# A change to a kernel

A Trainium2 kernel in raw Bass. Each change is traced through the code before it is run; then its result is given, and at the end why.

## The inputs

From the reference program:

~~~python
D_MODEL = 1024
BATCH = 1
SEQ = 256
DEPTH = 1
DEC_BATCH = 8
DEC_SEQ = 4
PAST_LEN = 2048
PAGE_SIZE = 128
D_MIX = D_MODEL
D_ATTN = D_MIX // 2
D_SSM = D_MIX - D_ATTN
HEAD_DIM = 64
N_HEADS = D_ATTN // HEAD_DIM
N_KV_HEADS = 2
GQA_GROUP = N_HEADS // N_KV_HEADS
WINDOW = 128
SSM_GROUP = 16
N_SSM_GROUPS = D_SSM // SSM_GROUP
SSM_STATE = 64
N_EXPERTS = 32
TOP_K = 4
D_FF = D_MODEL
SWIGLU_LIMIT = 7.0
SWIGLU_ALPHA = 1.702
MOE_BLOCK = 128
RMS_EPS = 1e-6
NEG_INF = -1e30
D_KV = N_KV_HEADS * HEAD_DIM
D_IN_PROJ = D_ATTN + 2 * D_KV + D_SSM
kernel_name = 'hymba_swa_sink_s5_moe_step'
~~~

The reference program's inputs, by name, type and shape:

~~~text
x_prompt: float32 [1, 256, 1024]
x_sample: float32 [8, 4, 1024]
cache_k: float32 [1, 8, 128, 2, 64]
cache_v: float32 [1, 8, 128, 2, 64]
state_ssm_re: float32 [1, 8, 32, 64]
state_ssm_im: float32 [1, 8, 32, 64]
norm_mix_g: float32 [1, 1024]
w_in: float32 [1, 1024, 1280]
q_norm_g: float32 [1, 64]
k_norm_g: float32 [1, 64]
attn_sinks: float32 [1, 8]
ssm_lambda_re: float32 [1, 32, 64]
ssm_lambda_im: float32 [1, 32, 64]
ssm_b_re: float32 [1, 32, 64, 16]
ssm_b_im: float32 [1, 32, 64, 16]
ssm_c_re: float32 [1, 32, 16, 64]
ssm_c_im: float32 [1, 32, 16, 64]
ssm_d: float32 [1, 32, 16]
ssm_log_dt: float32 [1, 32]
w_glu: float32 [1, 512, 1024]
b_glu: float32 [1, 1024]
attn_out_norm_g: float32 [1, 512]
ssm_out_norm_g: float32 [1, 512]
w_out: float32 [1, 1024, 1024]
norm_ffn_g: float32 [1, 1024]
w_router: float32 [1, 1024, 32]
b_router: float32 [1, 32]
w_gate_up: float32 [1, 32, 1024, 2048]
b_gate_up: float32 [1, 32, 2048]
w_down: float32 [1, 32, 1024, 1024]
b_down: float32 [1, 32, 1024]
~~~

## The kernel

This version passes the check below. Parts that the changes do not touch are left out, as marked.

~~~python
import numpy as np
import concourse.bass as bass
from concourse import mybir
F32 = mybir.dt.float32
I32 = mybir.dt.int32
U32 = mybir.dt.uint32
ALU = mybir.AluOpType
ACT = mybir.ActivationFunctionType
AX = mybir.AxisListType
P = 128
D = 1024
KT = D // P
NP, NB, NS = 256, 8, 4
NSAMP = NB * NS
# ... lines 15 to 18 left out
HD = 64
NG, SG, SS = 32, 16, 64
ST = NG * SS // P
NE, TOPK = 32, 4
SLOTS = 64
HALF = D // 2
MT = 96
# ... lines 26 to 31 left out
FEW = 32
# ... lines 33 to 44 left out
TT = ((0, P), (P, P), (2 * P, T - 2 * P))
# ... lines 46 to 59 left out
def build(nc, a):
# ... lines 61 to 68 left out
    GU, DN = 0, 65536
# ... lines 70 to 83 left out
    v_tok = sb("v_tok", [3, P], GU + 60672)
# ... lines 85 to 111 left out
    taps = sb("taps", [CT, P], o)
# ... lines 113 to 222 left out
    banks = nc.alloc_psum_tensor("banks", [P, 8 * 512], F32)
    pb = [banks[:, 512 * k:512 * k + 512] for k in range(8)]
# ... lines 225 to 227 left out
    def S(name):
        if name not in sems:
            sems[name] = nc.alloc_semaphore(name)
        return sems[name]
    x_in = [S(f"x_in{h}") for h in range(2)]
    for n in ("par_in cols_in b_in ones_in const_in c_in mask_in cache_in wglu_in wout_in "
              "w1_in late_in out_done "
              "xsq_ready xg_ready sum_ready ms_ready r_mix_ready u_proj un_ready u_ready proj_done proj_free "
              "sq_ready qk_sum vs_ready rq_ready qk_ready v_ready v_turned v_tok_ready "
              "par_dve par_act w1c_ready v_zero_ready v_power bt_turned bt_ready k_ready kd_ready tz_ready "
              "mag4_ready r_scan_ready x_ready x_free hin_ready hlast_ready "
              "y_done y_ready ysq_ready y_poly tanh_ready gelu_ready "
              "score_ready score_used neg_ready exp_done sum_inv p_ready pt_turned pt_ready pv_ready a_part_ready "
              "asq_ready asum_ready qs_ready av_ready ar_ready cleared outA_done xmid_ready "
# ... lines 242 to 289 left out
    def first_gu(sp, x, rows):
        for r in rows:
# ... lines 292 to 322 left out
            x = [expert_at(k, i * 2 + (k + 2)) for k in range(2)]
            dn(x[0], i * 2, 0)
            gu(x[0], i * 2 + 1)
            dn(x[1], i * 2 + 1, 1)
            gu(x[1], i * 2 + 2)
        x = [expert_at(k, NE - 2 + k) for k in range(2)]
        dn(x[0], NE - 4, 0)
        gu(x[0], NE - 3)
        gu(x[1], NE - 2)
        for h in range(2):
            sp.wait_ge(S("dn_used"), (NE - 3) * 4 + 2 * (h + 1))
            if h == 0:
                load_dn(sp, x[1], 0, 1)
        src = a["w_dn"][bass.ds(x[1], 1), 2:4].rearrange("o c p k f -> (o c p k) f").rearrange("(p i) f -> p i f", i=4)
        sp.dma_start(dn_ring[3][:, 0:2], src[:, 0:2]).then_inc(dn_in[3], 16)
        sp.dma_start(dn_ring[3][:, 2:4], src[:, 2:4]).then_inc(S("dn_last"), 16)
    LAST_PARTS = ((0, 3, False), (2, 1, True), (1, 2, True), (3, 0, True))
    def last_pair(c, banks_at):
        return xT[:, c::4], pair[banks_at].rearrange("p (h f) -> p h f", h=2)[:, :, 0:T]
    def vsq(c):
        return (p1, p2)[c // 2][:, c % 2]
    def v_glu(x, c):
        return g_rot[c % 2][:, x]
    def toeplitz_block(sp, j, tau):
        n = P - 32 * tau
        sp.dma_start(Tz[32 * tau:32 * tau + 32].rearrange("p (q j) c -> p q j c", j=4)[:, :, j, 32 * tau:],
                     taps[32 * j:32 * j + 32, :, 0:n]).then_inc(S("tz_ready"), 16)
    def y_piece(copy, j, t, *how):
        rows = slice(32 * t, 32 * t + 32)
        copy(yT[32 * j:32 * j + 32, :, t:T:L], pb[j][rows, 0:CT * NC].rearrange("p (q c) -> p q c", q=CT), *how).then_inc(
            S("y_ready"), 1)
    def gelu_tmp(c):
        return qT[:, c]
    def gelu_square(act, c):
        if c == 0:
            act.wait_ge(S("y_ready"), 16)
        nc.scalar.activation(gelu_tmp(c), yT[:, c], ACT.Square).then_inc(S("ysq_ready"), 1)
    def gelu_tanh(act, c):
        act.wait_ge(S("y_poly"), c + 1)
# ... lines 362 to 367 stand in the diff
            sp.dma_start(xT[:, 4 * h:4 * h + 4, :], a["xT"][:, 4 * h:4 * h + 4, :]).then_inc(x_in[h], 16)
        for c in range(CT):
            sp.dma_start(w_in[:, c], a["w_in"][:, c]).then_inc(wu_in[c], 16)
        for c in range(3):
            sp.dma_start(w_in[:, 4 + 2 * c:6 + 2 * c], a["w_in"][:, 4 + 2 * c:6 + 2 * c]).then_inc(wq_in[c], 16)
        sp.dma_start(cacheK[:], a["cacheK"]).then_inc(S("cache_in"), 16)
        sp.dma_start(cacheV[:], a["cacheV"]).then_inc(S("cache_in"), 16)
        sp.dma_start(w_r[:], a["w_r"]).then_inc(S("late_in"), 16)
        sp.dma_start(b_gu[:], a["b_gu"]).then_inc(S("late_in"), 16)
        sp.dma_start(b_dn[:], a["b_dn"]).then_inc(S("late_in"), 16)
        for d in range(L):
            tau = L - 1 - d
            sp.wait_ge(S("w1c_ready"), d + 1)
            if d == 0:
                sp.wait_ge(S("cleared"), 2)
            for j in range(4):
                for h in range(2):
                    sp.dma_start(W1[32 * tau + SG * h:32 * tau + SG * h + SG, j, :, :, SS * h:SS * h + SS],
                                 W1c[32 * j + SG * h:32 * j + SG * h + SG, d]).then_inc(S("w1_in"), 16)
        sp.wait_ge(S("v_zero_ready"), 6)
        sp.dma_start(mask_p[:], a["mask_p"]).then_inc(S("mask_in"), 16)
        sp.dma_start(mask_s[:], a["mask_s"]).then_inc(S("mask_in"), 16)
        sp.dma_start(w_out[:], a["w_out"][:, 0:CT]).then_inc(S("wout_in"), 16)
        sp.wait_ge(S("qk_ready"), 2)
        sp.wait_ge(S("v_tok_ready"), 3)
        sp.wait_ge(S("v_ready"), 1)
        sp.dma_start(a["new_k"][:], kT[:, P:T]).then_inc(S("out_done"), 16)
        sp.dma_start(a["new_v"][:], vT[:, P:T]).then_inc(S("out_done"), 16)
        sp.wait_ge(S("cache_in"), 32)
        sp.dma_start(a["roll_k"][:], cacheK[:, :, NS:WIN]).then_inc(S("out_done"), 16)
        sp.dma_start(a["roll_v"][:], cacheV[NS:WIN]).then_inc(S("out_done"), 16)
        sp.wait_ge(S("kd_ready"), 2)
        sp.wait_ge(S("cleared"), 4)
        for j in range(4):
            for tau in range(4):
                toeplitz_block(sp, j, tau)
        sp.wait_ge(S("x_ready"), 2)
        sp.dma_start(w_glu[:], a["w_glu"]).then_inc(S("wglu_in"), 16)
        sp.wait_ge(S("asum_ready"), 1)
        first_gu(sp, 0, range(0, 5))
        sp.wait_ge(S("y_done"), 4)
        sp.wait_ge(S("hlast_ready"), 2)
# ... lines 410 to 435 left out
        for k, c in enumerate((0, 2, 1, 3)):
# ... lines 437 to 442 left out
    def _(pe):
# ... lines 444 to 483 left out
        def inputs(half):
            if half == 0:
# ... lines 486 to 490 left out
            for n in range(8):
                t = 8 * half + n
# ... lines 493 to 497 left out
        def kernels():
            pe.wait_ge(S("v_tok_ready"), 3)
# ... lines 500 to 507 left out
            last.then_inc(S("k_ready"), 1)
# ... lines 509 to 516 left out
        def busy(bank, src, n):
            for _ in range(n):
                mm(pb[bank][:, 0:src.shape[1]], ident[:], src, True, True)
        def score(n):
            kind, kv, part = SCORES[n]
            bank = pb[5 + n % 2]
            if n >= 2:
                pe.wait_ge(S("score_used"), n - 1)
            elif n == 0:
                pe.wait_ge(S("proj_free"), 5)
                pe.wait_ge(S("qk_ready"), 2)
            else:
                pe.wait_ge(S("v_ready"), 1)
            rows = slice(HD * kv, HD * kv + HD)
            if kind == "p0":
                for i in range(4):
                    last = mm(bank[:, i * P:(i + 1) * P], qT[rows, i, 0:P], kT[rows, 0:P], True, True)
            elif kind == "p1":
                for i in range(2):
                    last = mm(bank[:, i * 2 * P:(i + 1) * 2 * P], qT[rows, 2 * part + i, P:2 * P], kT[rows, 0:2 * P],
                              True, True)
            elif kind == "s":
                pe.wait_ge(S("qs_ready"), 1)
                pe.wait_ge(S("cache_in"), 32)
                last = mm(bank[:], q_s[rows], cacheK[rows, 4 * part:4 * part + 4, :], True, True)
            else:
                last = mm(bank[:, 0:NSAMP], q_s[rows], kT[rows, NP:T], True, True)
            last.then_inc(S("score_ready"), 1)
        def turn(n):
            kind, kv, part = TURNS[n]
            bank = pb[5 + n % 2]
            if n < 2:
                pe.wait_ge(S("score_used"), 12)
            else:
                pe.wait_ge(S("pt_ready"), n - 1)
            pe.wait_ge(S("p_ready"), {"p0": 1, "p1": 2, "s": 3 + kv, "n": 3 + kv}[kind])
            for i in range(1 if kind == "n" else 4):
                if kind == "p0":
                    src = s_p0[:, 4 * kv + i]
                elif kind == "p1":
                    src = s_p1[:, 4 * kv + i, part * P:(part + 1) * P]
                elif kind == "s":
                    src = s_s[:, kv, (4 * part + i) * WIN:(4 * part + i + 1) * WIN]
                else:
                    src = s_s[:, kv, NB * WIN:]
                m = src.shape[1]
# ... lines 563 to 572 stand in the diff
                at = [PT_AT[k] * P for k, u in enumerate(TURNS) if u[1] == kv]
                if n == 0:
                    last = mm(out, v_tok[:, 0, d], pT[:, at[0]:at[0] + 512], True, True, tile_position=(0, HD * kv))
                elif n == 1:
                    for b in range(2):
                        last = mm(out, v_tok[:, b, d], pT[:, at[1 + b]:at[1 + b] + 512], b == 0, b == 1,
                                  tile_position=(0, HD * kv))
                else:
                    pe.wait_ge(S("cache_in"), 32)
                    for b in range(NB):
                        f = at[3 + b // 4] + (b % 4) * P
                        mm(out[:, 0:P], cacheV[:, b, d], pT[:, f:f + P], b == 0, False, tile_position=(0, HD * kv))
                    last = mm(out[:, 0:P], v_tok[0:NSAMP, 2, d], pT[0:NSAMP, at[5]:at[5] + P], False, True,
                              tile_position=(0, HD * kv))
            last.then_inc(S("pv_ready"), 1)
        def turn_gate_bias():
            pe.wait_ge(S("late_in"), 48)
            pe.wait_ge(S("un_ready"), CT)
            src = b_gu[:].rearrange("p (g b k) -> p b g k", b=2, k=2)
            dst = pb[0].rearrange("p (g i k) -> p i g k", i=2, k=2)
            for i in range(2):
                for b in range(2):
                    last = mm(dst[HD * b:HD * b + HD, i], ident[:, i:P:2], src[:, b], True, True,
                              tile_position=(0, HD * b))
            last.then_inc(S("bias_turned"), 1)
        turn_b(0)
        turn_gate_bias()
        for n in range(6):
            score(n)
        pe.wait_ge(S("vs_ready"), 5)
        for t, (f, n) in enumerate(TT):
            pe.transpose(pb[7][0:n, t * P:(t + 1) * P], vT[:, f:f + n], ident[:]).then_inc(S("v_turned"), 1)
        turn_b(1)
        for n in range(6, 12):
            score(n)
        inputs(0)
        kernels()
# ... lines 610 to 619 stand in the diff
            for k in range(CT):
                last = mm(pb[4 + m % 4][:, 0:T], w_out[:, k, m * P:(m + 1) * P], aT[:, k], k == 0, k == CT - 1)
            last.then_inc(S("outA_done"), 1)
        pe.wait_ge(S("wout_in"), 16)
# ... lines 624 to 629 stand in the diff
        outputs(0)
        pe.wait_ge(S("asq_ready"), 4)
        mm(pb[3][:, 0:T], ones[:], sq_a[:, 0], True, True).then_inc(S("asum_ready"), 1)
        outputs(1)
# ... lines 634 to 640 stand in the diff
            m = n // 2 + CT * (n % 2)
            if n >= 4:
                pe.wait_ge(S("ga_ready" if n % 2 == 0 else "th_glu"), n // 2 - 1)
            for k in range(CT):
                if n == 0:
                    pe.wait_ge(S("gelu_ready"), k + 1)
                last = mm(pb[n % 4][:, 0:T], w_glu[:, k, m * P:(m + 1) * P], yT[:, k], k == 0, k == CT - 1)
            last.then_inc(S("glu_done"), 1)
        pe.wait_ge(S("xmid_ready"), KT)
        for c in range(CT - 1):
            pe.wait_ge(S("ssq_ready"), c + 1)
            mm(pb[4][:, 0:T], ones[:], vsq(c), c == 0, False)
        pe.wait_ge(S("late_in"), 48)
        pe.wait_ge(S("xmid_ready"), KT)
        for i in range(2):
            for q in range(4):
                last = mm(pb[6][NE * q:NE * q + NE, i * P:(i + 1) * P],
                          b_dn[:].rearrange("p (e k) -> p k e", k=KT)[:, 2 * q + i], ident[:], True, True,
                          tile_position=(0, NE * q))
        last.then_inc(S("bias_turned"), 1)
        def router_part(h):
            def square(q):
                pe.wait_ge(S("x2sq_ready"), 4 * h + q + 1)
                return mm(pb[4][NE * q:NE * q + NE, 0:T], ones[:, 0:NE], x2sq[:, q], h == 0, h == 1,
                          tile_position=(0, NE * q))
            def logit(q):
                k, g = 4 * h + q, (q + 1) % 4
                pe.wait_ge(S("xn_ready"), k + 1)
                return mm(pb[7][NE * g:NE * g + NE, 0:T], w_r[:, k], xg[:, k], h == 0, h == 1, tile_position=(0, NE * g))
            if h == 0:
                pe.wait_ge(S("sv_ready"), 1)
            for q in range(3):
                square(q)
            for q in range(3):
                logit(q)
            square(3).then_inc(S("x2sum_ready"), 1)
            last = logit(3)
            if h == 1:
                last.then_inc(S("logits_ready"), 1)
# ... lines 680 to 694 left out
        def fold_rows(bank, src, n):
            for t, (f, w) in enumerate(MTS):
                last = mm(pb[bank][0:w, t * n:(t + 1) * n], src[:, f:f + w], fold[:, 0:n], True, True)
            last.then_inc(S("logits_ready"), 1)
        for u in range(6):
            t, half = u // 2, u % 2
# ... lines 701 to 705 left out
            for k in range(4):
                last = pe.transpose(pb[XB[u]][0:n, k * P:(k + 1) * P], xg[:, 4 * half + k, f:f + n], ident[:])
# ... lines 708 to 774 left out
        def turn_hidden(w):
            for part, copied in enumerate(("g_copied", "l_copied")):
# ... lines 777 to 789 left out
        def combine_last():
# ... lines 791 to 793 left out
            for c, banks_at, added in LAST_PARTS:
                for h in range(2):
                    q = 2 * h + c // 2
                    rows = slice(FEW * q, FEW * q + FEW)
                    last = mm(pair[banks_at][:, 512 * h:512 * h + T], ye_s[rows, (c % 2) * P:(c % 2 + 1) * P], gT_s[rows],
# ... lines 799 to 850 left out
        def combine(p, w, s, kind, halves=(0, 1)):
# ... lines 852 to 857 left out
            for half in halves:
                if half and kind != "mid":
                    pe.wait_ge(S("acc_done"), p * 4 + 2)
                if kind != "few":
                    for n in range(2):
                        c = 2 * n + half
                        if half and kind == "mid":
                            pe.wait_ge(S("acc_done"), p * 4 + (n + 1))
                        for h in range(2):
                            rows = slice(SLOTS * h, SLOTS * h + SLOTS)
                            last = mm(pb[(2, 6)[n] + h][:, 0:T], ye[rows, c * P:(c + 1) * P], gT[rows], True, kind == "mid")
                        if kind == "mid":
                            last.then_inc(S("comb_done"), 1)
                if kind != "mid":
                    for n in range(2):
                        for q in (n, n + 2):
                            rows = slice(FEW * q, FEW * q + FEW)
                            last = mm(pb[(2, 6)[n] + q // 2][:, 0:T], ye_s[rows, half * P:(half + 1) * P], gT_s[rows],
                                      kind == "few", True, tile_position=(FEW * q, 0))
                        last.then_inc(S("comb_done"), 1)
        def gate_bias(halves):
            pe.wait_ge(S("gT_ready"), 1)
            pe.wait_ge(S("bias_ready"), 2)
            for i in halves:
                for n in range(2):
                    if i:
                        pe.wait_ge(S("acc_done"), n + 1)
                    for h in range(2):
                        q = 2 * h + n
                        rows = slice(NE * q, NE * q + NE)
                        last = mm(pb[(2, 6)[n] + h][:, 0:T], bdnT[rows, i * P:(i + 1) * P], gT[rows], True, True,
                                  tile_position=(NE * q, 0))
                    last.then_inc(S("comb_done"), 1)
        def expert(p, w, s, kind, before, after, j, fill):
# ... lines 892 to 905 left out
            for half, rows in enumerate((range(4, second), range(second, 8))):
                if before == "bias":
                    gate_bias((half,))
                else:
                    combine(p, w_before, s_before, before, (half,))
                gate_up(p, w, s, kind, rows)
# ... lines 912 to 967 left out
    def _(act):
        A = nc.scalar.activation
# ... lines 970 to 973 left out
        for x, src in enumerate(("c_re", "c_im")):
# ... lines 975 to 1002 left out
        HALVES = [(slice(HD * h, HD * h + HD), slice(SG * h, SG * h + SG)) for h in range(2)]
        act.wait_ge(S("cleared"), 1)
        A(V[:, :, 0, 0], cT[:, 0], ACT.Copy).then_inc(S("v_zero_ready"), 1)
        A(V[:, :, 1, 0], cT[:, 1], ACT.Copy, scale=-1.0).then_inc(S("v_zero_ready"), 1)
        for x, sign in ((0, 1.0), (1, -1.0)):
            for rows, c in HALVES:
                A(v16[0][rows, :, x], cT[rows, x, :, c], ACT.Copy, scale=sign).then_inc(S("v_zero_ready"), 1)
        def place_power(d):
            act.wait_ge(S("v_power"), d + 1)
            for rows, c in HALVES:
                A(V[rows, :, :, d + 1, c], v16[(d + 1) % 2][rows], ACT.Copy).then_inc(S("v_zero_ready"), 1)
        def scan_factors():
            act.wait_ge(S("b_in"), 17)
            act.wait_ge(S("const_in"), 96)
            act.wait_ge(S("mag4_ready"), 1)
            for t in range(ST):
                last = A(r_scan[:, t], wide(scan_pat[:, 0:T:L], 1, 2), ACT.Copy, scale=mag4[:, t:t + 1])
            last.then_inc(S("r_scan_ready"), 1)
        scan_factors()
        def place_inputs(j):
            act.wait_ge(S("un_ready"), CT)
            rows = slice(32 * j, 32 * j + 32)
            for tau in range(L):
                A(U4[32 * tau:32 * tau + 32, j], uN[rows, :, tau], ACT.Copy).then_inc(S("u_ready"), 1)
        for i in range(5):
            act.wait_ge(S("proj_done"), i + 1)
            bank = pb[5 + i % 2][:, 0:T]
            if i:
                act.wait_ge(S("qk_sum"), i)
            A(qsq[:], bank, ACT.Square).then_inc(S("sq_ready"), 1)
            A(qT[:, i] if i < 4 else kT[:], bank, ACT.Copy, scale=col(C_GQ if i < 4 else C_GK)).then_inc(
                S("proj_free"), 1)
            if i < 4:
                place_inputs(i)
                if i:
                    place_power(i - 1)
        for heads in (slice(0, CT), slice(CT, CT + 1)):
            rsqrt(vv[:, heads], vv[:, heads], vv[:, heads], [("vs_ready", heads.stop)], "rq_ready")
        place_power(3)
        def place_b(x):
            act.wait_ge(S("bt_turned"), x + 1)
            if x == 0:
                act.wait_ge(S("cleared"), 3)
            for h in range(2):
                A(bT[SS * h:SS * h + SS, x].rearrange("p q (j h c) -> p h (q j) c", h=2, c=SG)[:, h],
                  pb[4][0:SS].rearrange("p (j h c) -> p h j c", h=2, c=SG)[:, h], ACT.Copy).then_inc(S("bt_ready"), 1)
        place_b(0)
        act.wait_ge(S("bias_turned"), 1)
# ... lines 1051 to 1056 stand in the diff
                pieces = [(s_p0[:, i], i) for i in range(8)]
            elif n == 1:
                pieces = [(s_p1[:, i], 8 + i) for i in range(8)]
            else:
                pieces = [(s_s[:, n - 2], 14 + n)]
            act.wait_ge(S("neg_ready"), 1 if n < 2 else 2)
            for k, (ap, i) in enumerate(pieces):
                last = A(ap, ap, ACT.Exp, bias=st_neg[:, i:i + 1], accum_out=st_sum[:, i:i + 1])
            last.then_inc(S("exp_done"), 1)
        def weights(n):
            if n == 0:
                pieces = [(s_p0[:, i], i) for i in range(8)]
            elif n == 1:
                pieces = [(s_p1[:, i], 8 + i) for i in range(8)]
            else:
                pieces = [(s_s[:, n - 2], 14 + n)]
            act.wait_ge(S("sum_inv"), min(n, 2) + 1)
            for ap, i in pieces:
                last = A(ap, ap, ACT.Copy, scale=st_sum[:, i:i + 1])
            last.then_inc(S("p_ready"), 1)
        def sink_part(cols_of):
            A(st_snk[:, cols_of], st_snk[:, cols_of], ACT.Exp).then_inc(S("exp_done"), 1)
        def place_weights(n):
            act.wait_ge(S("pt_turned"), n + 1)
            kind = TURNS[n][0]
            rows, width = (NSAMP, P) if kind == "n" else (P, 512)
            A(pT[0:rows, PT_AT[n] * P:PT_AT[n] * P + width], pb[5 + n % 2][0:rows, 0:width], ACT.Copy).then_inc(
                S("pt_ready"), 1)
        softmax_part(0)
        sink_part(slice(0, 8))
        softmax_part(1)
# ... lines 1088 to 1098 stand in the diff
        weights(3)
        for n in range(6, 12):
            place_weights(n)
        act.wait_ge(S("tz_ready"), 16 * 16)
# ... lines 1103 to 1109 stand in the diff
                last = A(aT[:, i, n * P:n * P + w], rows[:, i], ACT.Copy, scale=col(C_GATT + i))
            last.then_inc(S("a_part_ready"), 1)
            if n == 2:
                A(sq_a[:, :, n * P:n * P + w], rows, ACT.Square).then_inc(S("asq_ready"), 1)
        for j in range(4):
            act.wait_ge(S("y_done"), j + 1)
            for t in range(2):
                y_piece(A, j, t, ACT.Copy)
            if j == 0:
                rsqrt(v_rot[:, 0], v_rot[:, 0], v_rot[:, 0], [("av_ready", 1)], "ar_ready")
        for c in range(CT):
            gelu_square(act, c)
        for c in range(CT):
            gelu_tanh(act, c)
        for c in range(CT):
            act.wait_ge(S("glu_done"), 2 * c + 1)
            if c >= 2:
                act.wait_ge(S("s_ready"), c - 1)
            A(v_glu(0, c), pb[(2 * c) % 4][:, 0:T], ACT.Identity, scale=0.5, bias=col(C_BA + c)).then_inc(S("ga_ready"), 1)
            act.wait_ge(S("glu_done"), 2 * c + 2)
            A(v_glu(1, c), pb[(2 * c + 1) % 4][:, 0:T], ACT.Tanh, scale=0.25, bias=col(C_BG + c)).then_inc(S("th_glu"), 1)
            if c:
                act.wait_ge(S("s_ready"), c)
                A(vsq(c - 1), uT[:, c - 1], ACT.Square).then_inc(S("ssq_ready"), 1)
        load_log_exp()
        act.wait_ge(S("s_ready"), CT)
        A(vsq(CT - 1), uT[:, CT - 1], ACT.Square).then_inc(S("ssq_ready"), 1)
        rsqrt(v_rot[:, 0], v_rot[:, 0], v_rot[:, 0], [("sv_ready", 1)], "sr_ready")
        for k in range(KT):
            act.wait_ge(S("x2_ready"), k + 1)
            if k == 4:
                act.wait_ge(S("x2sum_ready"), 1)
            if k == 0:
                act.wait_ge(S("sn_ready"), CT)
            A(x2sq[:, k % 4], xT[:, k], ACT.Square).then_inc(S("x2sq_ready"), 1)
        act.wait_ge(S("x2sum_ready"), 2)
        A(sumT[:], pb[4][:, 0:T], ACT.Copy).then_inc(S("r2sum_ready"), 1)
        rsqrt(rt[0:MT], rt[0:MT], rt[0:MT], [("x2v_ready", 2)], "rt_ready")
        act.wait_ge(S("bias_turned"), 2)
        A(bdnT[:], pb[6][:, 0:2 * P], ACT.Copy).then_inc(S("bias_ready"), 1)
        XB = (0, 1, 2, 3, 6, 7)
        act.wait_ge(S("outB_done"), KT)
        for u in range(6):
# ... lines 1153 to 1155 left out
            half = x_tok[u // 2][0:MT, (u % 2) * HALF:(u % 2 + 1) * HALF]
            A(half.rearrange("p (s i f) -> p s f i", i=GU_ROWS, f=P),
              pb[XB[u]][0:MT, :].rearrange("p (s f i) -> p s f i", i=GU_ROWS, f=P), ACT.Copy,
# ... lines 1159 to 1162 left out
        def act_gathered(g):
            act.wait_ge(S("gathered"), g + 1)
            A(gath[:], pb[5][:], ACT.Copy).then_inc(S("gath_ready"), 1)
        def act_turned(g):
            act.wait_ge(S("xe_turned"), g + 1)
            A(xe[:].rearrange("p c h s -> p (c h s)"), pb[6][:], ACT.Copy).then_inc(S("xe_ready"), 1)
        def act_gates(b):
            act.wait_ge(S("g_turned"), b + 1)
            A(gT[:], pb[7][:, 0:T], ACT.Copy).then_inc(S("gT_ready"), 1)
        def act_gate(e):
            act.wait_ge(S("g_acc"), e + 1)
            A(blocks_out(raw[:, 0]), blocks_in(pb[0]), ACT.Copy).then_inc(S("g_copied"), 1)
# ... lines 1175 to 1177 left out
        def act_result(p):
            act.wait_ge(S("dn_used"), p * 4 + 4)
            A(ye[:], pb[4][:], ACT.Copy, scale=0.5).then_inc(S("ye_ready"), 1)
        def act_gathered_s(g):
            act.wait_ge(S("gather_s"), g * 2 + 1)
            A(gath_s[:], pb[7][:, 0:2 * P], ACT.Copy).then_inc(S("copied_s"), 1)
        def act_turned_s(g):
            act.wait_ge(S("gather_s"), g * 2 + 2)
            A(xe_s[:].rearrange("p c q s -> p (c q s)"), pb[7][:, 2 * P:4 * P], ACT.Copy).then_inc(S("copied_s"), 1)
        def act_gates_s(s):
            act.wait_ge(S("g_turned_s"), s + 1)
            A(gT_s[:], pb[6][:, 0:T], ACT.Copy).then_inc(S("gT_s_ready"), 1)
        def act_raw_s(p):
            act.wait_ge(S("gu_used"), p * 8 + 8)
            A(blocks_out(raw_s[:]), blocks_in(pb[5]), ACT.Copy).then_inc(S("raw_s_ready"), 1)
# ... lines 1193 to 1195 left out
        def act_result_s(p):
            act.wait_ge(S("dn_used"), p * 4 + 4)
            A(ye_s[:], pb[7][:, 0:2 * P], ACT.Copy, scale=0.5).then_inc(S("ye_s_ready"), 1)
# ... lines 1199 to 1246 left out
        for n in (1, 3):
            act.wait_ge(S("comb_done"), 4 * NE + (n + 1))
            two, summed = last_pair(*LAST_PARTS[n][:2])
            A(two, summed, ACT.Copy).then_inc(S("tail_done"), 1)
# ... lines 1251 to 1264 left out
    def _(dve):
        X = nc.vector
# ... lines 1267 to 1282 left out
        link(X.scalar_tensor_tensor(out=ta, in0=tb, scalar=-TWO_PI_HI, in1=ta, op0=ALU.mult, op1=ALU.add))
        link(X.scalar_tensor_tensor(out=ta, in0=tb, scalar=-TWO_PI_LO, in1=ta, op0=ALU.mult, op1=ALU.add))
# ... lines 1285 to 1297 left out
        X.scalar_tensor_tensor(out=ta, in0=are, scalar=-1.0, in1=l_re, op0=ALU.add, op1=ALU.mult)
        X.scalar_tensor_tensor(out=ang, in0=are, scalar=-1.0, in1=l_im, op0=ALU.add, op1=ALU.mult)
# ... lines 1300 to 1336 left out
                dve.wait_ge(S("v_zero_ready"), 6 + 2 * (d - 1))
            n = 2 * ST * SG
            o1, o2 = [c[:].rearrange("p t x c -> p (t x c)")[:, 0:n].rearrange("p (t x c) -> p t x c", t=ST, x=2)
                      for c in (c1, c2)]
            src, dst = v16[d % 2][:], v16[(d + 1) % 2][:]
            X.tensor_tensor(o1, src, wide(wide(a_st[:, 0], 2, 2), 3, SG), ALU.mult)
            link(X.tensor_tensor(o2, src, wide(wide(a_st[:, 1], 2, 2), 3, SG), ALU.mult))
            X.tensor_tensor(dst[:, :, 0], o1[:, :, 0], o2[:, :, 1], ALU.add)
            X.tensor_tensor(dst[:, :, 1], o1[:, :, 1], o2[:, :, 0], ALU.subtract).then_inc(S("v_power"), 1)
        def powers(tab, first, m, n):
            src = tab[:, :, :, first:first + n]
            k = first + m - 1
            o1, o2 = t1[:, :, :, 0:n], t2[:, :, :, 0:n]
            re = wide(wide(tab[:, 0, :, k], 1, 2), 3, n)
            im = wide(wide(tab[:, 1, :, k], 1, 2), 3, n)
            X.tensor_tensor(o1, src, re, ALU.mult)
            link(X.tensor_tensor(o2, src, im, ALU.mult))
            d = slice(first + m, first + m + n)
            X.tensor_tensor(tab[:, 0, :, d], o1[:, 0], o2[:, 1], ALU.subtract)
            link(X.tensor_tensor(tab[:, 1, :, d], o1[:, 1], o2[:, 0], ALU.add))
        def start_tables():
            X.memset(e_tab[:, 0, :, 0], 1.0)
            X.memset(e_tab[:, 1, :, 0], 0.0)
            X.memset(f_tab[:, 0, :, 0], 1.0)
            X.memset(f_tab[:, 1, :, 0], 0.0)
            link(X.tensor_copy(e_tab[:, :, :, 1], p_tab[:, :, :, 2]))
        def middle_tables():
            link(X.tensor_copy(f_tab[:, :, :, 1], e_tab[:, :, :, 8]))
        def sample_start():
            dve.wait_ge(S("mag4_ready"), 1)
            link(X.tensor_tensor(a_four[:], p_tab[:, :, :, 2], wide(mag4[:], 1, 2), ALU.mult))
            o1 = c1[:].rearrange("p t x c -> p (t x c)")[:, 0:2 * ST * NB].rearrange("p (t x b) -> p t x b", t=ST, x=2)
            o2 = c2[:].rearrange("p t x c -> p (t x c)")[:, 0:2 * ST * NB].rearrange("p (t x b) -> p t x b", t=ST, x=2)
            dve.wait_ge(S("const_in"), 96)
            X.tensor_tensor(o1, h0[:], wide(wide(a_four[:, 0], 2, 2), 3, NB), ALU.mult)
            link(X.tensor_tensor(o2, h0[:], wide(wide(a_four[:, 1], 2, 2), 3, NB), ALU.mult))
            X.tensor_tensor(a_h0[:, :, 0], o1[:, :, 0], o2[:, :, 1], ALU.subtract)
            link(X.tensor_tensor(a_h0[:, :, 1], o1[:, :, 1], o2[:, :, 0], ALU.add))
        def angle_table(half):
# ... lines 1376 to 1383 stand in the diff
                return wide(f_tab[:, x, tiles], 3, 8)
            def fast(x):
                return wide(e_tab[:, x, tiles, 0:8], 2, 8)
            o1, o2 = [grid8(c[:].rearrange("p t x c -> p (t x c)")[:, 0:8 * PC].rearrange("p (t c) -> p t c", t=8))
                      for c in (c1, c2)]
            X.tensor_tensor(grid8(E[:, 0, tiles]), slow(0), fast(0), ALU.mult)
            X.tensor_tensor(o1, slow(1), fast(1), ALU.mult)
            X.tensor_tensor(grid8(E[:, 1, tiles]), slow(1), fast(0), ALU.mult)
            link(X.tensor_tensor(o2, slow(0), fast(1), ALU.mult))
            X.tensor_tensor(grid8(E[:, 0, tiles]), grid8(E[:, 0, tiles]), o1, ALU.subtract)
            link(X.tensor_tensor(grid8(E[:, 1, tiles]), grid8(E[:, 1, tiles]), o2, ALU.add))
        def recur(half):
            tiles = slice(8 * half, 8 * half + 8)
            x = four.rearrange("p (t f) -> p t f", t=8)[:, :, 0:2 * NC].rearrange("p t (x c) -> p t x c", x=2)
            cos, sin = wide(E[:, 0, tiles], 2, 2), wide(E[:, 1, tiles], 2, 2)
            dve.wait_ge(S("x_ready"), half + 1)
            if half:
                dve.wait_ge(S("hlast_ready"), 1)
            else:
                dve.wait_ge(S("v_zero_ready"), 6 + 2 * L)
# ... lines 1404 to 1411 stand in the diff
            if half == 0:
                dve.wait_ge(S("r_scan_ready"), 1)
            link(X.tensor_tensor_scan(G_rot[:].rearrange("p t x c -> p (t x c)"),
                                      r_scan[:, tiles].rearrange("p t x c -> p (t x c)"),
                                      w_rot[:].rearrange("p t x c -> p (t x c)"), 0.0, ALU.mult, ALU.add))
            if half == 0:
                weight_sums(7, slice(16, 18))
            g = G_rot[:, :, :, 0:PC]
            X.tensor_tensor(c1[:], g, cos, ALU.mult)
            link(X.tensor_tensor(c2[:], g, sin, ALU.mult))
            m, e = PC - 1, slice(PC - 1, PC)
            X.tensor_copy(Hin[:, tiles, :, PC:NC], h0[:, tiles])
            X.tensor_tensor(Hin[:, tiles, 0, 1:PC], c1[:, :, 0, 0:m], c2[:, :, 1, 0:m], ALU.subtract)
            X.tensor_tensor(Hin[:, tiles, 1, 1:PC], c1[:, :, 1, 0:m], c2[:, :, 0, 0:m], ALU.add).then_inc(S("hin_ready"), 1)
            X.tensor_tensor(h_last[:, tiles, 0, 0:1], c1[:, :, 0, e], c2[:, :, 1, e], ALU.subtract)
            X.tensor_tensor(h_last[:, tiles, 1, 0:1], c1[:, :, 1, e], c2[:, :, 0, e], ALU.add)
            X.tensor_copy(h_last[:, tiles, :, 1:NB + 1], G_rot[:, :, :, PC:NC]).then_inc(S("hlast_ready"), 1)
        def skip_selector():
            link(X.tensor_reduce(c_sel[:], ident[:].rearrange("p (j c) -> p c j", j=4), AX.X, ALU.add))
            link(X.tensor_tensor(d_sel[:], wide(cols[:, C_D:C_D + CT], 2, 32), wide(c_sel[:], 1, CT), ALU.mult))
        def weight_sums(done, part):
            dve.wait_ge(S("exp_done"), done)
            link(X.tensor_tensor(st_sum[:, part], st_sum[:, part], st_snk[:, part], ALU.add))
            X.reciprocal(st_sum[:, part], st_sum[:, part]).then_inc(S("sum_inv"), 1)
        def masked_scores(n):
            kind, kv, part = SCORES[n]
            bank = pb[5 + n % 2]
            dve.wait_ge(S("score_ready"), n + 1)
            if n == 0:
                dve.wait_ge(S("mask_in"), 32)
            sc = HD ** -0.5
            if kind == "p0":
                ops = [(s_p0[:, 4 * kv + i], bank[:, i * P:(i + 1) * P], mask_p[:, P:2 * P], 4 * kv + i) for i in range(4)]
            elif kind == "p1":
                ops = [(s_p1[:, 4 * kv + 2 * part + i], bank[:, i * 2 * P:(i + 1) * 2 * P], mask_p[:],
                        8 + 4 * kv + 2 * part + i) for i in range(2)]
            elif kind == "s":
                f = part * 512
                ops = [(s_s[:, kv, f:f + 512], bank[:], mask_s[:, f:f + 512], 16 + 3 * kv + part)]
            else:
                ops = [(s_s[:, kv, NB * WIN:], bank[:, 0:NSAMP], mask_s[:, NB * WIN:], 18 + 3 * kv)]
# ... lines 1453 to 1470 left out
        def norm_finish(bank, dst, n, eps, ready, signal):
            dve.wait_ge(S(ready), 1)
            X.tensor_scalar(dst, pb[bank][:, 0:T], 1 / n, eps, ALU.mult, ALU.add).then_inc(S(signal), 1)
# ... lines 1474 to 1479 left out
            X.scalar_tensor_tensor(out=yT[:, c], in0=gelu_tmp(c), scalar=1.0, in1=yT[:, c], op0=ALU.add,
                                   op1=ALU.mult).then_inc(S("gelu_ready"), 1)
        def xmid(m):
            dve.wait_ge(S("outA_done"), m + 1)
            if m:
                dve.wait_ge(S("xmid_ready"), m)
            link(X.tensor_tensor(v_rot[:, 1], pb[4 + m % 4][:, 0:T], v_rot[:, 0], ALU.mult))
            X.tensor_tensor(xT[:, m], xT[:, m], v_rot[:, 1], ALU.add).then_inc(S("xmid_ready"), 1)
        def head_mean(i):
            dve.wait_ge(S("qk_sum"), i + 1)
            X.scalar_tensor_tensor(out=vv[:, i], in0=pb[(7, 4, 7, 4, 7)[i]][:, 0:T], scalar=1 / HD, in1=ms[:],
                                   op0=ALU.mult, op1=ALU.add).then_inc(S("vs_ready"), 1)
        dve.wait_ge(S("ms_ready"), 2)
        power(0)
        powers(p_tab, 0, 1, 1)
        powers(p_tab, 1, 1, 1)
        head_mean(0)
        power(1)
        head_mean(1)
        start_tables()
        powers(e_tab, 1, 1, 1)
        power(2)
        powers(e_tab, 1, 2, 2)
        head_mean(2)
        powers(e_tab, 1, 4, 4)
        power(3)
        middle_tables()
        powers(f_tab, 1, 1, 1)
        head_mean(3)
        powers(f_tab, 1, 2, 2)
        powers(f_tab, 1, 4, 3)
        angle_table(0)
        head_mean(4)
        dve.wait_ge(S("rq_ready"), 1)
        X.tensor_tensor(qT[:], qT[:], vv[:, 0:CT], ALU.mult).then_inc(S("qk_ready"), 1)
        dve.wait_ge(S("rq_ready"), 2)
        X.tensor_tensor(kT[:], kT[:], vv[:, CT], ALU.mult).then_inc(S("qk_ready"), 1)
        dve.wait_ge(S("proj_done"), 6)
        X.tensor_tensor(vT[:], pb[6][:, 0:T], r_mix[:], ALU.mult).then_inc(S("v_ready"), 1)
# ... lines 1519 to 1535 stand in the diff
        X.tensor_tensor(sq_a[:, 0], sq_a[:, 0], sq_a[:, 1], ALU.add)
        link(X.tensor_tensor(sq_a[:, 2], sq_a[:, 2], sq_a[:, 3], ALU.add))
        X.tensor_tensor(sq_a[:, 0], sq_a[:, 0], sq_a[:, 2], ALU.add).then_inc(S("asq_ready"), 1)
        for j in range(4):
            dve.wait_ge(S("y_done"), j + 1)
            for t in range(2, 4):
                y_piece(X.tensor_copy, j, t)
            if j == 0:
                norm_finish(3, v_rot[:, 0], DS, EPS, "asum_ready", "av_ready")
        dve.wait_ge(S("ar_ready"), 1)
        xmid(0)
        for c in range(CT):
            gelu_poly(c)
        for c in range(CT):
            gelu_end(c)
        for m in range(1, KT):
            xmid(m)
        for c in range(CT):
            dve.wait_ge(S("ga_ready"), c + 1)
            dve.wait_ge(S("th_glu"), c + 1)
            X.scalar_tensor_tensor(out=uT[:, c], in0=v_glu(1, c), scalar=1.0, in1=v_glu(0, c), op0=ALU.add,
                                   op1=ALU.mult).then_inc(S("s_ready"), 1)
            dve.wait_ge(S("s_ready"), c + 1)
            X.tensor_scalar(aT[:, c], uT[:, c], col(C_GSSM + c), None, ALU.mult).then_inc(S("sn_ready"), 1)
        norm_finish(4, v_rot[:, 0], DS, 4 * EPS, "ssum_ready", "sv_ready")
        X.tensor_reduce(fold[:], ident[:].rearrange("p (j c) -> p c j", j=4), AX.X, ALU.add)
        X.memset(pos[:], -1.0)
        X.memset(list_f[:], 0.0)
        X.memset(list_shift[:], 0.0)
        X.memset(one_row[:], 1.0)
        X.tensor_copy(iota2[:, 0], iota[:, 0:SLOTS])
        r = 2
        X.tensor_copy(rank_at[:, 0:2], iota[:, 0:2])
        for kind in ("many", "mid", "few"):
            at = [p for p in range(2, NE) if KINDS[p] == kind]
            while at:
                step = at[1] - at[0] if len(at) > 1 else 1
                n = next((m for m in range(1, len(at)) if at[m] != at[0] + m * step), len(at))
                X.tensor_copy(rank_at[:, at[0]:at[n - 1] + 1:step], iota[:, r:r + n])
# ... lines 1575 to 1584 left out
        M = slice(0, MT)
# ... lines 1586 to 1616 left out
        link(X.scalar_tensor_tensor(out=Q, in0=pb[4][M, 0:3 * NE].rearrange("p (t e) -> p t e", t=3), scalar=1.0,
                                    in1=sel[M], op0=ALU.add, op1=ALU.mult))
# ... lines 1619 to 1641 left out
        def hidden(p, w, s, x):
# ... lines 1643 to 1645 left out
            for part, dst in enumerate((hg, hl)):
# ... lines 1647 to 1662 left out
        def hidden_s(s, passes, x):
# ... lines 1664 to 1666 left out
            for part, dst in enumerate((hg_s, hl_s)):
# ... lines 1668 to 1681 left out
        def accumulate(b):
            for n, c in enumerate((0, 2, 1, 3)):
# ... lines 1684 to 1695 left out
        link(X.scalar_tensor_tensor(out=key[:], in0=cnt[:], scalar=float(SLOTS), in1=ids, op0=ALU.mult, op1=ALU.subtract))
# ... lines 1697 to 1807 left out
    def _(pool):
# ... lines 1809 to 1818 left out
        pool.wait_ge(S("kd_ready"), 1)
        G.tensor_tensor(taps[:, :, 0:32], taps[:, :, 0:32], d_sel[:], ALU.add).then_inc(S("kd_ready"), 1)
        pool.wait_ge(S("hlast_ready"), 2)
# ... lines 1822 to 1851 left out
def layout(x):
# ... lines 1853 to 1862 left out
    def parameter(v):
        states = v.reshape(ST, P).T
        rows = np.repeat(v.reshape(CT, 8, SS), SG, axis=1)
        return np.concatenate([states, rows.transpose(1, 0, 2).reshape(P, CT * SS)], 1)
    b_raw = np.zeros((P, 2, CT, 2, SS), np.float32)
    c_mat = np.zeros((2, 2, SS, ST, 2, SG), np.float32)
    for n, (b, c) in enumerate((("ssm_b_re", "ssm_c_re"), ("ssm_b_im", "ssm_c_im"))):
# ... lines 1870 to 1924 left out
~~~

## The check

Each version is built for the chip and then run in the instruction-level simulator with its race detector on. The run must end, and the outputs must be finite and agree with the reference within bounds. A version can fail by a data race, a semaphore race, a deadlock, NaN or inf, wrong values, a read of memory that it has not written, or a refusal by the build. The simulator fills memory that was never written with NaN and refuses most reads of bytes that still belong to an earlier tile. The race detector takes semaphore waits and drains, with what follows from them, as order. Queue order serves between TensorE's matmuls and transposes, except in the row-tile case below; on another engine it does not order a compute instruction's write after an earlier compute instruction's read, whatever the distance. It also counts as data races, when nothing orders them, two engines on one PSUM bank and 32-partition quadrant, reads included; two matmuls from different row tiles of one tiling mode into one bank and quadrant; and two Pool instructions in which different Q7 cores both read or both write the same 16 partitions, the cores being counted from each operand's start partition. A wait on an engine's compute instruction covers its earlier compute instructions. Most reads of SBUF or PSUM bytes last written under another tensor's name are refused, padding included.

## Change 1, to the kernel above

~~~diff
--- before.py
+++ after.py
@@ -362,6 +362,7 @@
         nc.scalar.activation(gelu_tmp(c), gelu_tmp(c), ACT.Tanh, scale=GELU_C).then_inc(S("tanh_ready"), 1)
     block = nc.Block()
     block.__enter__()
+    VALUES_AT = (4, 7, 5)
     @block.sync
     def _(sp):
         for h in range(2):
@@ -563,10 +564,10 @@
                 last = pe.transpose(bank[0:m, i * P:(i + 1) * P], src, ident[:])
             last.then_inc(S("pt_turned"), 1)
         def values(n):
-            bank = pb[5 + n % 2]
-            pe.wait_ge(S("pt_ready"), 12)
-            if n == 2:
-                pe.wait_ge(S("a_part_ready"), 1)
+            bank = pb[VALUES_AT[n]]
+            pe.wait_ge(S("pt_ready"), (2, 6, 12)[n])
+            if n == 1:
+                pe.wait_ge(S("kd_ready"), 1)
             for kv in range(2):
                 out = bank[HD * kv:HD * kv + HD, :]
                 d = slice(HD * kv, HD * kv + HD)
@@ -610,10 +611,13 @@
         for n in range(2):
             turn(n)
         inputs(1)
-        for n in range(2, 12):
+        for n in range(2, 6):
             turn(n)
-        for n in range(3):
-            values(n)
+        values(0)
+        values(1)
+        for n in range(6, 12):
+            turn(n)
+        values(2)
         def out_a(m):
             if m >= 4:
                 pe.wait_ge(S("xmid_ready"), m - 3)
@@ -624,6 +628,7 @@
         pe.wait_ge(S("tz_ready"), 16 * 16)
         pe.wait_ge(S("a_part_ready"), 3)
         out_a(0)
+        out_a(1)
         pe.wait_ge(S("x_free"), 2)
         pe.wait_ge(S("v_zero_ready"), 6 + 2 * L)
         pe.wait_ge(S("hin_ready"), 2)
@@ -634,7 +639,7 @@
         outputs(2)
         pe.wait_ge(S("av_ready"), 1)
         outputs(3)
-        for m in range(1, KT):
+        for m in range(2, KT):
             out_a(m)
         pe.wait_ge(S("wglu_in"), 16)
         for n in range(2 * CT):
@@ -1051,6 +1056,9 @@
         A(b_gu[:], pb[0][:], ACT.Copy).then_inc(S("bias_ready"), 1)
         act.wait_ge(S("qk_ready"), 1)
         A(q_s[:].rearrange("p (i q) -> p i q", i=CT), qT[:, :, NP:T], ACT.Copy).then_inc(S("qs_ready"), 1)
+        act.wait_ge(S("v_turned"), 3)
+        for t, (f, n) in enumerate(TT):
+            A(v_tok[0:n, t], pb[7][0:n, t * P:(t + 1) * P], ACT.Copy).then_inc(S("v_tok_ready"), 1)
         place_b(1)
         def softmax_part(n):
             if n == 0:
@@ -1088,11 +1096,11 @@
         sink_part(slice(8, 16))
         weights(0)
         weights(1)
-        act.wait_ge(S("k_ready"), 1)
-        A(taps[:].rearrange("p q c -> p (q c)"), pb[7], ACT.Copy).then_inc(S("kd_ready"), 1)
         softmax_part(2)
         softmax_part(3)
         sink_part(slice(16, 18))
+        act.wait_ge(S("k_ready"), 1)
+        A(taps[:].rearrange("p q c -> p (q c)"), pb[7], ACT.Copy).then_inc(S("kd_ready"), 1)
         for n in range(6):
             place_weights(n)
         weights(2)
@@ -1103,7 +1111,7 @@
         for n in range(3):
             act.wait_ge(S("pv_ready"), n + 1)
             w = P if n < 2 else NSAMP
-            rows = pb[5 + n % 2][:, 0:4 * w].rearrange("p (i q) -> p i q", i=4)
+            rows = pb[VALUES_AT[n]][:, 0:4 * w].rearrange("p (i q) -> p i q", i=4)
             if n < 2:
                 A(sq_a[:, :, n * P:n * P + w], rows, ACT.Square).then_inc(S("asq_ready"), 1)
             for i in range(CT):
@@ -1376,8 +1384,6 @@
             tiles = slice(8 * half, 8 * half + 8)
             if half == 0:
                 dve.wait_ge(S("u_ready"), 16)
-            else:
-                dve.wait_ge(S("hlast_ready"), 1)
             def grid8(ap):
                 return ap.rearrange("p t (a b) -> p t a b", a=8)
             def slow(x):
@@ -1404,8 +1410,6 @@
             X.tensor_tensor(c1[:], x[:, :, :, 0:PC], cos, ALU.mult)
             X.tensor_tensor(c2[:], x[:, :, :, 0:PC], sin, ALU.mult)
             X.tensor_tensor(w_rot[:, :, :, PC:NC], x[:, :, :, PC:NC], a_h0[:, tiles], ALU.add).then_inc(S("x_free"), 1)
-            if half == 0:
-                weight_sums(4, slice(8, 16))
             dve.wait_ge(S("x_free"), half + 1)
             X.tensor_tensor(w_rot[:, :, 0, 0:PC], c1[:, :, 0], c2[:, :, 1], ALU.add)
             link(X.tensor_tensor(w_rot[:, :, 1, 0:PC], c1[:, :, 1], c2[:, :, 0], ALU.subtract))
@@ -1519,17 +1523,15 @@
         for n in range(6):
             masked_scores(n)
         maxima_prompt()
-        dve.wait_ge(S("v_turned"), 3)
-        for t, (f, n) in enumerate(TT):
-            X.tensor_copy(v_tok[0:n, t], pb[7][0:n, t * P:(t + 1) * P]).then_inc(S("v_tok_ready"), 1)
         for n in range(6, 12):
             masked_scores(n)
         maxima_sample()
         skip_selector()
         weight_sums(2, slice(0, 8))
         sample_start()
+        weight_sums(4, slice(8, 16))
+        angle_table(1)
         recur(0)
-        angle_table(1)
         recur(1)
         dve.wait_ge(S("hlast_ready"), 2)
         dve.wait_ge(S("asq_ready"), 3)
~~~

### Trace

1. The hunks in order.
 - A tuple `VALUES_AT = (4, 7, 5)`.
 - PE `values(n)`: banks 5, 6, 5 become 4, 7, 5. The wait on `pt_ready` 12 becomes 2, 6, 12, `n == 1` waits `kd_ready` 1, and the `a_part_ready` 1 wait for `n == 2` goes.
 - PE order: turns 0-1, `inputs(1)`, turns 2-5, `values(0)`, `values(1)`, turns 6-11, `values(2)`.
 - PE: `out_a(1)` moves up beside `out_a(0)`, and the later loop starts at 2.
 - ACT: three `v_tok` copies out of `pb[7]`, before `place_b(1)`.
 - ACT: the `taps` copy (`k_ready`, `kd_ready`) moves behind softmax parts 2, 3 and the last sink part.
 - ACT: the attention evacuation reads `VALUES_AT[n]`.
 - DVE: `angle_table(1)` loses its `hlast_ready` 1 wait and `recur(0)` loses `weight_sums(4, ...)`.
 - DVE: the `v_tok` copies go, `weight_sums(4, ...)` follows `sample_start()`, and `angle_table(1)` precedes `recur(0)`.

2. `v_tok` on ACT. PE transposes into `pb[7]` after `vs_ready` 5, so DVE's `head_mean` reads of banks 7 and 4 are over. ACT waits `v_turned` 3 and increments `v_tok_ready` three times. The copies write the same rows `v_tok[0:n, t]`, n = 128, 128, 32. Could ACT block PE here? PE reaches the transposes after scores 0-5. Score 5 needs `score_used` 4 from DVE, and any sample score needs `qs_ready`, which ACT gives before its new wait. PE then runs `turn_b(1)`, which satisfies `place_b(1)`. The next shown writer of bank 7 is the kernels step, behind `pe.wait_ge(S("v_tok_ready"), 3)`. No cycle and no open access here.

3. `values(0)` into bank 4. Does ACT's `place_b(1)` still read `pb[4]`? PE waits `pt_ready` 2, set by `place_weights(1)`, which ACT issues well after `place_b(1)`. A wait on an engine's compute instruction covers its earlier compute instructions, so that read is finished. The operands come from `place_weights(0)` and `(1)`: for `n == 0` each kv half takes one block of 512, the two p0 turns. This closes with count 2.

4. `values(1)` into bank 7. The live contents there are the kernels, read by `A(taps[:]..., pb[7], ACT.Copy).then_inc(S("kd_ready"), 1)`. Pool waits for `kd_ready` 1 before giving the second increment, so level 1 can only mean ACT's copy. PE waits for that level. The operands need turns 2-5, and `pt_ready` 6 means `place_weights(0)` to `(5)`. Ordered.

5. Does the moved `kd_ready` close a cycle? ACT runs softmax 0, sink, softmax 1, sink: `exp_done` 4. DVE `weight_sums(2)` gives `sum_inv` 1 and `weight_sums(4)` gives 2, both ahead of `recur(0)`. ACT's `weights(0)` and `weights(1)` proceed. Softmax 2 and 3 need `neg_ready` 2 from `maxima_sample()`, already issued on DVE. After the sink part `exp_done` is 7. `k_ready` comes from PE before turn 0. ACT then does `place_weights(0..5)`, PE turn 3 needs `pt_ready` 2, turn 5 needs 4. `weights(2)` needs `sum_inv` 3 from `weight_sums(7, ...)` inside `recur(0)`, which needs `x_ready` 1 and `exp_done` 7; nothing in that chain asks for turn 6. PE turn 6 needs `pt_ready` 5 and `p_ready` 3. No wait cycle among the printed lines.

6. `values(2)` into bank 5. Its last earlier reader is `place_weights(10)` (5 + 10 % 2 = 5), covered by `pt_ready` 12. `values(0)` no longer uses bank 5, so dropping the wait on `a_part_ready` 1 leaves no unordered reader. Closed.

7. `angle_table(1)` before `recur(0)`. It writes `c1` and `c2`, which `sample_start` read last. That function ends in `link(...)` on its final `a_h0` write, and the link is followed by `weight_sums(4)` with its own semaphore wait and link. The definition of `link` is left out; its use is as a completion wait. `recur(0)` then rewrites `c1` after the closing `link` of the table's `E` write. The two halves of `E` use tiles 0-7 and 8-15. The address of `E` is left out, so whether half 1 shares bytes with anything still live cannot be settled from the print.

8. Removed `weight_sums(4)` in `recur(0)`: the line after it is `dve.wait_ge(S("x_free"), half + 1)`, which itself orders `c1` and `c2` before their use. The wait stays, so nothing is lost.

9. `out_a(1)`. PE executes `pe.wait_ge(S("a_part_ready"), 3)`, `out_a(0)`, `out_a(1)`. The body waits only for m >= 4, so m = 1 has no wait of its own. Its output is `pb[4 + m % 4][:, 0:T]` = `pb[5]`, columns 0-287, all 128 partitions. Who read bank 5 last? ACT, in the trip n = 2, with `rows = pb[VALUES_AT[2]]` = `pb[5][:, 0:128]` (w = 32, 4 * 32).

10. Is that read covered by `a_part_ready` 3? The trip in ACT order:
 - `act.wait_ge(S("pv_ready"), 3)`;
 - four copies `A(aT[:, i, ...], rows[:, i], ...)`, the last incrementing `a_part_ready` to 3;
 - then `if n == 2: A(sq_a[:, :, ...], rows, ACT.Square).then_inc(S("asq_ready"), 1)`.
 
 For n = 0 and 1 the Square stands ahead of the copies, but for n = 2 it is behind the increment. `a_part_ready` 3 covers the copies and not this Square, which still reads bank 5.

11. Does anything else on PE wait for it before `out_a(1)`? The waits just ahead are `wout_in` 16, `tz_ready` 256 and `a_part_ready` 3. `tz_ready` comes from SP transfers unconnected with the Square. ACT's next completions that could imply it (`y_ready`, `ar_ready`) are not awaited there. PE's first wait that covers it is `pe.wait_ge(S("asq_ready"), 4)`, after `outputs(0)`: the fourth increment is DVE's, itself behind `dve.wait_ge(S("asq_ready"), 3)`. `out_a(1)` used to follow that wait; now it precedes it. `out_a(0)` in between takes PE time but creates no order.

12. `out_a(0)` in bank 4: its readers were the trip n = 0 Square and copies, all before `a_part_ready` 1. Safe. Bank 7 for m = 3 comes after `asq_ready` 4. The later reader `xmid(1)` waits `outA_done` 2, which still counts in m order.

13. Consequence of steps 9-11: a TensorE write to `pb[5]` and a ScalarE read of `pb[5]` with no order, on the same columns 0-127 and in all four quadrants. By the Trainium skill's PSUM page, two engines on one bank and quadrant collide rather than being arbitrated, and TensorE and ScalarE are independent queues. No address argument rescues it.

14. Weighing: the deadlock checks, the moved bank reads and the `v_tok` and `taps` orders close on printed waits. The unseen placement of `E` stays open but is only a possibility. The unordered pair on bank 5 exists on every schedule, since the semaphore graph has no edge from the n = 2 Square to `out_a(1)`. Forecast: the race detector reports a PSUM data race between `out_a(1)` and ACT's last `sq_a` Square.

Verdict before the run: it fails with a data race (chance of passing: 4 in 100).

### Result

The version failed with a data race.

~~~text
PsumBankConflict: PSUM bank conflict (core 0): PE WRITE(banks) and the earlier Activation READ(banks) both use PSUM bank 5, partitions 0-31, and nothing orders them: the earlier instruction is Activation instruction #164 and engine PE is only synchronized with Activation instructions through #163.
Prior Instruction I-3473 : ACT Activation out=[dt.float32@sq_a_61_set+256:[[1152, 128], [288, 4], [1, 32]]] in=[dt.float32@banks_set+2560:[[4096, 128], [1, 128]], 0, 1, 0] func=ActivationFunctionType.Square  update:S[asq_ready]++1
Current Instruction I-1017 :  PE Matmult out=[dt.float32@banks_set+2560:[[4096, 128], [1, 288]]] in=[dt.float32@aT_90_set:[[1152, 128], [1, 288]], dt.float32@w_out_88_set+128:[[4096, 128], [1, 128]]] start_tensor_calc=True stop_tensor_calc=False tile_size=(128, 128) tile_position=(0, 0) 
~~~

## Trying a fix

Steps 9 to 11 found this. The current PE write, columns 0-287 of bank 5, is `out_a(1)`; the earlier Activation instruction #164 is the n = 2 Square, bumping `asq_ready`. PE knows only #163, the copy behind `a_part_ready` 3. A wait for `asq_ready` 3 supplies the order.

~~~diff
--- before.py
+++ after.py
@@ -629,4 +629,5 @@
         pe.wait_ge(S("a_part_ready"), 3)
         out_a(0)
+        pe.wait_ge(S("asq_ready"), 3)
         out_a(1)
         pe.wait_ge(S("x_free"), 2)
~~~

ACT gives `asq_ready` 1, 2 and 3 in its own order, and DVE gives the fourth only after waiting for 3, so level 3 means the n = 2 Square is finished. That Square needs only `pv_ready` 3, already given, so no wait cycle forms, and the fourth increment is ordered behind the counted ones. Banks 6 and 7 for m = 2 and 3 still follow `asq_ready` 4. The risk left is a later fault hidden so far, likely only in left-out lines. Chance of passing: 90 in 100.

The patched version passed the check.

The run confirms that `asq_ready` 3 orders `out_a(1)` behind the last Square; the patched version was not run on a chip. It cures the fault and keeps both matmul groups early, giving up only the overlap of `out_a(1)` with that Square. Putting the n = 2 Square ahead of its copies on ACT would also serve, but no run tested that. No single hunk is proven alone.

## Why change 1 failed

The deciding rule is in the check and on the Trainium skill's PSUM page: two engines on one bank and quadrant need a semaphore between them, whatever the columns. Before the change `out_a(1)` stood after `pe.wait_ge(S("asq_ready"), 4)`, whose last increment DVE gives behind its own wait for 3. A chip is exposed too: that page says the hardware does not arbitrate, so an overlap raises an error and can spoil data.

The trace in hindsight. Steps 9 to 11 decided it and hold.

Steps 3 to 5 rested on `TURNS` and `PT_AT`, which are left out, for which `pT` blocks each product reads. Step 7 rested on the left-out `link` and address of `E`, and left the latter open. The patched version keeps these orders and passed, so the check finds no fault in them. The trace named no second fault, and the run showed none.

To carry over. When a matmul into a PSUM bank is moved ahead of a semaphore wait, find the last access, read or write, that each other engine makes to that bank and quadrant, and check that a remaining wait counts that access's own increment or one ordered after it, on whichever engine, not only that of an earlier instruction in the same loop trip.
